# A change to a kernel

A Trainium2 kernel in raw Bass. Each change is traced through the code before it is run; then its result is given, and at the end why.

## The inputs

From the reference program:

~~~python
D_MODEL = 1024
BATCH = 1
SEQ = 512
DEPTH = 2
HEAD_DIM = 64
N_EVEN = (DEPTH + 1) // 2
N_ODD = DEPTH // 2
A_HEADS = D_MODEL // (4 * HEAD_DIM)
B_HEADS = D_MODEL // (2 * HEAD_DIM)
IDX_HEADS = 8
IDX_DIM = 64
TOPK_MAX = 256
C_HEADS = D_MODEL // HEAD_DIM
C_KV_HEADS = C_HEADS // 4
WINDOW = 128
FFN_HIDDEN = ((8 * D_MODEL // 3 + 255) // 256) * 256
Q_BLOCK = 128
NORM_EPS = 1e-6
EVEN_SIZES = (A_HEADS * 2 * HEAD_DIM,
              A_HEADS * 2 * HEAD_DIM,
              A_HEADS * 2 * HEAD_DIM,
              B_HEADS * HEAD_DIM,
              HEAD_DIM,
              HEAD_DIM,
              IDX_HEADS * IDX_DIM,
              IDX_DIM,
              IDX_HEADS)
EVEN_COLS = sum(EVEN_SIZES)
ODD_SIZES = (C_HEADS * HEAD_DIM, C_KV_HEADS * HEAD_DIM, C_KV_HEADS * HEAD_DIM)
ODD_COLS = sum(ODD_SIZES)
N_MIXERS = 2
N_A_LAYERS = (DEPTH + N_MIXERS - 1) // N_MIXERS
N_B_LAYERS = DEPTH // N_MIXERS
SSM_EXPAND = 2
D_INNER = SSM_EXPAND * D_MODEL
def setup_inputs(seed=0):
    out = dict(first_inputs(seed))
    for name, value in second_inputs(seed + 1).items():
        if name != "x":
            out[name + "_2"] = value
    return out
def setup_inputs(seed=0):
    import zlib
    import numpy as np
    out = dict(_drawn_inputs(seed))
    spreads = {}
    factors = {'norm_mix': 2.715,
     'norm_ffn': 4.725,
     'qn_a': 8.0,
     'kn_a': 8.0,
     'lam_q1': 5.867,
     'lam_k1': 8.0,
     'lam_q2': 5.776,
     'lam_k2': 8.0,
     'subln_a': 8.0,
     'qn_b': 8.0,
     'kn_b': 8.0,
     'qn_c': 8.0,
     'kn_c': 8.0,
     'sinks_c': 45.48,
     'cv_norm_2': 68.178,
     'cv_b_pw1_2': 162.968,
     'cv_dw_b_2': 200.0,
     'cv_ln_b_2': 114.229,
     'cv_b_pw2_2': 83.731,
     'ssm_norm_2': 5.618,
     'ssm_conv_b_2': 8.0,
     'ssm_d_2': 57.224,
     'ssm_gate_norm_2': 8.0,
     'cv_ln_g_2': 48.234,
     'ffn_norm_2': 6.909}
    for name, (base, spread) in spreads.items():
        noise = np.random.default_rng([zlib.crc32(name.encode()), seed]).standard_normal(out[name].shape)
        drawn = base * np.exp(spread * noise) if base else spread * noise
        out[name] = __import__('jax').numpy.asarray(drawn.astype(out[name].dtype))
    for name, factor in factors.items():
        out[name] = (out[name] * factor).astype(out[name].dtype)
    return out
~~~

## The kernel

This version passes the check below. Parts that the changes do not touch are left out, as marked.

~~~python
import math
from contextlib import ExitStack
import concourse.bass as bass
from concourse import mybir
ALU = mybir.AluOpType
ACT = mybir.ActivationFunctionType
AX_X = mybir.AxisListType.X
F32 = mybir.dt.float32
F32R = mybir.dt.float32r
P = 128
S = 512
NT = S // P
D = 1024
DC = D // P
HD = 64
# ... lines 16 to 18 left out
SLOT_K = 8
A_HEADS, B_HEADS, I_HEADS, C_HEADS, KV_HEADS = 4, 8, 8, 16, 4
# ... lines 21 to 24 left out
HPG = MH // MG
NCONV = 24
TAPS = 31
PE_TAPS = [7, 7, 7, 7, 7, 7, 12, 13]
POOL_TAPS = [4, 4, 4, 4, 4, 4, 5, 5]
# ... lines 30 to 41 left out
    at, out = 0, {}
# ... lines 43 to 47 left out
SLOT = slot_bases(8)
ROWS = {}
def stack_rows():
    at = 0
# ... lines 52 to 55 left out
    at = 128
# ... lines 57 to 63 left out
    at = 256
# ... lines 65 to 100 left out
def build(nc, t, out, sublayers=8):
    with ExitStack() as ctx:
        def sem(name):
            return ctx.enter_context(nc.semaphore(name))
# ... lines 105 to 123 left out
        ident = place("ident", [P, P])
# ... lines 125 to 128 left out
        after = place("after", [P, P])
# ... lines 130 to 137 left out
        qk_gain = place("qk_gain", [P, 6])
# ... lines 139 to 146 left out
        root = [place(f"root{j}", [P, S]) for j in range(2)]
        least = place("least", [P, 2, C_HEADS])
        total = place("total", [P, 2, C_HEADS])
        pinv = place("pinv", [P, C_HEADS])
# ... lines 151 to 156 left out
        def in_big(name, shape, kb, dt=F32):
            nbytes = 4
            for n in shape[1:]:
                nbytes *= n
            assert kb * KB + nbytes <= big_size, name
            return place(name, shape, dt, offset=big + int(kb * KB))
        x_tok = in_big("x_tok", [P, NT, D], 0)
        rows = in_big("rows", [P, NSTACK, P], 16)
        lam_row = in_big("lam_row", [1, 4, HD], 20)
        lam_prod = in_big("lam_prod", [1, 2, HD], 21)
# ... lines 167 to 178 left out
        bv = in_big("bv", [P, NT, HD], 44)
# ... lines 180 to 192 left out
        subln_col = place("subln_col", [P, 1])
        y_raw = root + sq
        y_power = sink_exp
# ... lines 196 to 210 stand in the diff
        xs_tok = in_big("xs_tok", [P, NT, DI], 32)
        b_tok = [in_big(f"b_tok{j}", [P, NT, P], 64 + 2 * j) for j in range(2)]
        b_cm = [in_big(f"b_cm{j}", [P, S], 68 + 2 * j) for j in range(2)]
# ... lines 214 to 231 left out
        bank = [ctx.enter_context(nc.psum_tensor(f"bank{j}", [P, S], F32)) for j in range(8)]
# ... lines 233 to 335 left out
        o_scored = sem("o_scored")
        o_biased = sem("o_biased")
        o_least = sem("o_least")
        o_exp = sem("o_exp")
        o_sink = sem("o_sink")
        o_sinkexp = sem("o_sinkexp")
# ... lines 342 to 350 stand in the diff
        xg_ready = sem("xg_ready")
        g_scaled = sem("g_scaled")
        s_scaled = sem("s_scaled")
# ... lines 354 to 372 left out
            return False, i, n % 4, P * (i + 1)
        def dsa_turn_banks(i):
            return ([(4, 0), (4, P * (i + 1))] if i < 2 else [(4, 0), (5, 0)])
# ... lines 376 to 382 stand in the diff
            return min(O_FILL, 5 * step // 3)
        def o_ends(step):
            return [7 + f // 8 for f in range(o_upto(step), o_upto(step + 1)) if f % 8 == 7] if step >= 0 else []
        def o_slot(j):
            return (SLOT["odd"] + 3 + (j - 4) // 2, j % 2) if j >= 4 else (SLOT["odd"] + j // 2, j % 2)
# ... lines 388 to 393 stand in the diff
        SCAN_FILL = [20 * s for s in range(13)] + [256, 272, 280, 288, 296, 304]
        OUT_ORDER = [(0, 0), (1, 0), (0, 1), (1, 1), (2, 0), (2, 1), (3, 0), (3, 1)]
        OUT_LAST = [2, 3, 5, 7]
        def scan_parts(s):
            lo, hi = SCAN_FILL[s], SCAN_FILL[s + 1]
            a, b = lo + (hi - lo) * 8 // 20, lo + (hi - lo) * 14 // 20
            return [list(range(lo, a)), list(range(a, b)), list(range(b, hi))]
# ... lines 401 to 416 left out
        ORDER = ["even", "out0", "gu0", "down0", "odd", "out1", "gu1", "down1", "ssm", "ssm_out", "gu2", "down2",
                 "cv", "pw2", "gu3", "down3", "end"]
# ... lines 419 to 435 left out
        H_BASE = {0: 0, 1: 8, 2: 16, 3: 24, 4: 32, 6: 40, "ln": 48, 8: 56}
# ... lines 437 to 458 left out
        def _(sp):
# ... lines 460 to 468 left out
            for j, name in enumerate(["qn_a", "kn_a", "qn_b", "kn_b", "qn_c", "kn_c"]):
                r = ROWS["qk_gain"] + j
                sp.dma_start(rows[r:r + 1, 0, :].rearrange("o (a d) -> o a d", a=2),
                             t[name].unsqueeze(1).to_broadcast([1, 2, HD])).then_inc(params_in, 16)
# ... lines 473 to 511 left out
            def load_swiglu(f):
# ... lines 513 to 522 left out
                with sp.Fori(0, 2) as i:
                    for j in range(6):
                        g, k0 = divmod(j, 3)
# ... lines 526 to 594 left out
        def scan_pool(pool):
# ... lines 596 to 598 left out
            def low_half(d):
                n, m = n0 + 3 + d // 2, d % 2
                half = slice(P * m, P * m + P)
                pool.wait_ge(w_rounded, 2 * n + m + 1)
                pool.tensor_tensor(w_lo[n % 2][:, :, half], w_raw[n % 2][:, :, half], w_hi[n % 2][:, :, half].bitcast(F32),
                                   ALU.subtract).then_inc(w_split, 1)
# ... lines 605 to 614 left out
            def weigh_x(u):
                g, i = divmod(u, NT)
                hd = slice(HPG * g, HPG * g + HPG)
# ... lines 618 to 623 left out
                pool.tensor_tensor(by_head(xdt[u % 2][:]), by_head(x), bc(dt_tok[:, i, hd]), ALU.mult).then_inc(x_weighted, 1)
                pool.wait_ge(x_weighted, u + 1)
                pool.tensor_tensor(by_head(x), by_head(x), bc(dskip_row[:, hd]), ALU.mult).then_inc(skip_done, 1)
# ... lines 627 to 649 left out
        def _(pool):
# ... lines 651 to 655 left out
            then(pool.memset(ident[:], 0.0))
            then(pool.affine_select(out=ident[:], in_=ident[:], compare_op=ALU.not_equal, fill=1.0, base=0,
# ... lines 658 to 660 left out
            then(pool.memset(head_ones[0:HD, 0:HD], 1.0))
            then(pool.memset(head_ones[HD:P, HD:P], 1.0))
# ... lines 663 to 680 left out
            def odd_units():
                n0, U = SLOT["odd"], O_UNITS
                def low_half(j):
                    n, m = o_slot(j)
                    n += 2
                    half = slice(P * m, P * m + P)
# ... lines 687 to 701 stand in the diff
                for m in range(2):
                    half = slice(width // 2 * m, width // 2 * m + width // 2)
                    pool.wait_ge(w_rounded, n * 2 + (m + 1))
                    pool.tensor_tensor(w_lo[parity][:, 0:nk, half], w_raw[parity][:, 0:nk, half],
                                       w_hi[parity][:, 0:nk, half].bitcast(F32), ALU.subtract).then_inc(w_split, 1)
            taps_in = [0]
            def pool_taps(c):
                tap = lambda k: cols[:, ROWS["dw_w"] + DC * k + c:ROWS["dw_w"] + DC * k + c + 1]
                acc = sq[c % 2]
                k0 = TAPS - POOL_TAPS[c]
# ... lines 712 to 716 left out
                pool.tensor_scalar(acc[:], u_pad[:, c, k0:k0 + S], tap(k0), None, ALU.mult).then_inc(own_tap_in, 1)
                taps_in[0] += 1
                for k in range(k0 + 1, TAPS):
# ... lines 720 to 723 left out
                    ins = pool.tensor_tensor(acc[:], acc[:], part[:], ALU.add)
# ... lines 725 to 728 left out
            def attention():
# ... lines 730 to 740 left out
                def scale_y(k):
                    y = y_raw[k][:].rearrange("p (h e) -> p h e", e=P)
                    pool.wait_ge(yb_inverse, 1)
                    pool.tensor_tensor(y, y, y_power[:, 4 * k:4 * k + 4].unsqueeze(2).to_broadcast([P, 4, P]), ALU.mult
                                       ).then_inc(yb_scaled, 1)
# ... lines 746 to 760 left out
                    pool_taps(n - SLOT["cv"] - 4)
# ... lines 762 to 775 left out
        def ssm_pe(pe, take, freed, one_cm, slot_cm, h_chunk, follows):
# ... lines 777 to 784 left out
            def turn(d):
                kind, g, r, c = dense(d)
                pe.wait_ge(conv_silu, 6 * g + r + 1)
                take(3, conv_copied, 5 * g + r + 1)
                src = tmp[d % 2] if kind == "x" else b_cm[g % 2]
                for i in range(NT):
                    ins = pe.transpose(bank[3][:, P * i:P * i + P], src[:, P * i:P * i + P], ident[:])
                ins.then_inc(conv_turned, 1)
            def piece(d, f):
# ... lines 794 to 816 left out
                else:
                    hi, lo = w_hi[n % 2][:, f, P * m:P * m + P], w_lo[n % 2][:, f, P * m:P * m + P]
                    if kind == "out":
                        s_hi, s_lo, last = gh[:, f, :, :], gl[:, f, :, :], False
                    else:
                        s_hi, s_lo, last = h_hi[:, f, :], h_lo[:, f, :], f == SLOT_K - 1
# ... lines 823 to 908 left out
            for j, (m, k) in enumerate(OUT_ORDER):
# ... lines 910 to 914 left out
                slot_cm(n, n % 2, lambda c: gh[:, c, :, :], lambda c: gl[:, c, :, :], dst, k0=SLOT_K * k,
                        first=k == 0, last=k == 1)
            assert follows(5) == 5
        def odd_pe(pe, take, slot_cm, half_cm, slot_tok, h_chunk):
            n0, U = SLOT["odd"], O_UNITS
# ... lines 920 to 923 left out
            def query_part(f):
                j, k = 7 + f // 8, f % 8
                n, m = o_slot(j)
                b = O_BANK[j]
# ... lines 928 to 930 left out
                hi, lo = w_hi[n % 2][:, k, P * m:P * m + P], w_lo[n % 2][:, k, P * m:P * m + P]
                pe.matmul(bank[b][:], hi, h_hi[:, k, :], start=k == 0, stop=False)
                pe.matmul(bank[b][:], hi, h_lo[:, k, :], start=False, stop=False)
                ins = pe.matmul(bank[b][:], lo, h_hi[:, k, :], start=False, stop=k == SLOT_K - 1)
                if k == SLOT_K - 1:
                    ins.then_inc(w_used, 1)
# ... lines 937 to 976 stand in the diff
                half_cm(n0 + 1, j - 2, take(O_BANK[j], o_normed, j + 1))
                sums(j - 2)
            for m in range(2):
# ... lines 980 to 982 left out
            half_cm(n0 + 3, 0, take(O_BANK[4], o_normed, 5))
            sums(3)
            half_cm(n0 + 3, 1, take(O_BANK[5], o_normed, 6))
# ... lines 986 to 1009 stand in the diff
                pe.wait_ge(glu_done, c + 1)
                pe.wait_ge(diag_ready, c + 1)
                take(6 + c % 2, taps_done, c + 1)
# ... lines 1013 to 1023 left out
            for j in range(4):
                for q, by in enumerate((glu_done, sig_done)):
                    dst = [take(2 * q + m, by, 2 * j + m + 1) for m in range(2)]
                    slot_cm(n0 + 2 * j + q, (n0 + 2 * j + q) % 2, lambda k: h_hi[:, k, :], lambda k: h_lo[:, k, :], dst,
                            before=h_chunk(6) if j == 0 and q == 0 else None)
# ... lines 1029 to 1042 left out
            out_project(SLOT["pw2"], 56, lambda k: ln_hi[:, k, :], lambda k: ln_lo[:, k, :],
                        before=lambda k: pe.wait_ge(h_ready, H_BASE["ln"] + k + 1), then_norm=follows(7))
        @block.tensor
        def _(pe):
            freed = [None] * 8
            def take(b, by, count):
                if freed[b] is not None:
                    pe.wait_ge(*freed[b])
                freed[b] = (by, count)
                return bank[b]
            def slot_cm(n, parity, src_hi, src_lo, dst, nk=SLOT_K, k0=0, first=True, last=True, before=None, widths=(P, P)):
                def three(m, k):
                    hi, lo = w_hi[parity][:, k, P * m:P * m + P], w_lo[parity][:, k, P * m:P * m + P]
# ... lines 1056 to 1071 left out
            def half_cm(n, m, dst):
                pe.wait_ge(w_split, 2 * n + m + 1)
                for k in range(SLOT_K):
                    hi, lo = w_hi[n % 2][:, k, P * m:P * m + P], w_lo[n % 2][:, k, P * m:P * m + P]
# ... lines 1076 to 1079 left out
            def one_cm(n, dst, before=None, middle=None):
                pe.wait_ge(w_split, 2 * n + 2)
                for k in range(SLOT_K):
# ... lines 1083 to 1086 left out
                    hi, lo = w_hi[n % 2][:, k, 0:P], w_lo[n % 2][:, k, 0:P]
# ... lines 1088 to 1160 left out
            pe.transpose(bank[5][:, 0:n], rows[0:n, 0, :], ident[0:n, 0:n]).then_inc(rows_t, 1)
# ... lines 1162 to 1186 left out
            def project(parts, nh, base_slot, qk_sq0, qk_root0, qk0, plain0, after_slot=None, mid_slot=None):
# ... lines 1188 to 1195 left out
                for s, part in enumerate(parts):
                    n = base_slot + s
                    banks = (chunk % 4, (chunk + 1) % 4)
                    before = h_chunk(nh) if s == 0 else None
# ... lines 1200 to 1245 left out
            def out_project(base_slot, x_base, src_hi, src_lo, kslots=1, before=None, then_norm=None):
                for m in range(4):
# ... lines 1248 to 1251 left out
                    for k in range(kslots):
                        n = base_slot + kslots * m + k
                        slot_cm(n, n % 2, src_hi, src_lo, dst, k0=SLOT_K * k, first=k == 0, last=k == kslots - 1,
                                before=before if m == 0 else None)
# ... lines 1256 to 1258 left out
            def swiglu(f, nh, then_norm):
# ... lines 1260 to 1279 left out
                def down_step(i, waits):
                    for g in range(2):
# ... lines 1282 to 1286 left out
                        for k0 in range(3):
                            j = 3 * g + k0
                            if m == 0:
                                pe.wait_ge(a_ready, m0 + min(8 * k0 + 8, FC) + AHEAD)
# ... lines 1291 to 1299 left out
            def attention():
                pe.wait_ge(qk_normed, 13)
                pe.wait_ge(plain_copied, 11)
                def scores(n):
# ... lines 1304 to 1308 left out
                    for t_ in range(2):
                        lo = HD * t_
# ... lines 1311 to 1313 left out
                def turn(n):
                    diff, i, q, w = att_unit(n)
                    pe.wait_ge(p_scaled, n + 1)
                    src = prob[n % 3]
                    if diff:
                        take(4, pt_copied, n + 1)
                        for j in range(i + 1):
                            ins = pe.transpose(bank[4][:, P * j:P * j + P], src[:, 0, P * j:P * j + P], ident[:])
                    else:
                        places = dsa_turn_banks(i)
                        for b in sorted({b for b, _ in places}):
                            take(b, pt_copied, n + 1)
                        for t_, (b, at) in enumerate(places):
                            for j in range(i + 1):
                                ins = pe.transpose(bank[b][:, at + P * j:at + P * j + P], src[:, t_, P * j:P * j + P], ident[:])
                    ins.then_inc(p_turned, 1)
# ... lines 1330 to 1348 left out
                def tile_back(k):
                    pe.wait_ge(yb_scaled, k + 1)
                    take(5, yb_ready, k + 1)
                    for c in range(4):
                        ins = pe.transpose(bank[5][:, P * c:P * c + P], y_raw[k][:, P * c:P * c + P], ident[:])
                    ins.then_inc(y_turned, 1)
                for s in range(ATT_STEPS):
# ... lines 1356 to 1366 left out
                    if s in (27, 29, 31, 33):
                        tile_back((s - 27) // 2)
                    if s % 3 < 2 and s // 3 < ADA_BLOCKS - ADA_PROJ:
                        for half in range(2):
                            ada_rows(2 * (ADA_PROJ + s // 3) + s % 3, half)
            def index_scores(v):
# ... lines 1373 to 1376 left out
                lo = HD * (h % 2)
                pe.matmul(bank[b][:, 0:w], iq[lo:lo + HD, h // 2, P * i:P * i + P], ik[lo:lo + HD, 0:w],
# ... lines 1379 to 1393 left out
            follows = lambda k: k if n_sub > k else 8
            out_project(SLOT["out0"], 8, lambda k: h_hi[:, k, :], lambda k: h_lo[:, k, :],
                        before=lambda k: pe.wait_ge(yb_ready if k < 4 else y_ready, 4), then_norm=follows(1))
            if n_sub > 1:
                swiglu(0, 1, follows(2))
# ... lines 1399 to 1405 stand in the diff
                ssm_pe(pe, take, freed, one_cm, slot_cm, h_chunk, follows)
            if n_sub > 5:
                swiglu(2, 5, follows(6))
            if n_sub > 6:
                cv_pe(pe, take, freed, slot_cm, h_chunk, out_project, follows)
            if n_sub > 7:
                swiglu(3, 7, 8)
            for c in range(DC):
                pe.wait_ge(h_scaled, h_made() + c + 1)
                take(c % 4, out_copied, c + 1)
                for i in range(NT):
                    ins = pe.transpose(bank[c % 4][:, P * i:P * i + P], stage[c % 4][:, P * i:P * i + P], ident[:])
                ins.then_inc(out_t, 1)
        def ssm_act(act, round_half):
# ... lines 1420 to 1423 left out
            act.activation(root[0][:], bank[7][:], ACT.Copy).then_inc(dt_cm_in, 1)
# ... lines 1425 to 1438 left out
            def copy_out(d):
# ... lines 1440 to 1444 left out
                act.activation(out_, bank[3][:].rearrange("p (i q) -> p i q", q=P), ACT.Copy).then_inc(conv_copied, 1)
# ... lines 1446 to 1506 left out
        def odd_act(act, round_half):
            n0, U = SLOT["odd"], O_UNITS
            def square(j):
# ... lines 1510 to 1513 left out
                act.activation(sq[j % 2][:], bank[O_BANK[j]][:], ACT.Square).then_inc(o_squared, 1)
                round_half(n + 2, m)
            def root_of(j):
# ... lines 1517 to 1519 left out
                act.activation(root[j % 2][:], bank[2][:], ACT.Sqrt, bias=eps_col[1e-6][:], scale=1.0 / HD).then_inc(o_root, 1)
            def prob_exp(u):
                hp, i, w = o_tile(u)
                act.wait_ge(o_least, u + 1)
                if u >= 4:
                    act.wait_ge(o_turned, u - 3)
                for t_ in range(2):
                    c = (2 * u + t_) % 32
                    act.activation(o_prob[u % 4][:, w * t_:w * t_ + w], o_neg[u % 3][:, w * t_:w * t_ + w], ACT.Exp, scale=-1.0,
                                   bias=least[:, c // 16, c % 16:c % 16 + 1],
                                   accum_out=total[:, c // 16, c % 16:c % 16 + 1]).then_inc(o_exp, 1)
                act.wait_ge(o_sink, u + 1)
                c = 2 * (u % 8)
                act.activation(sink_exp[:, c:c + 2], sink_exp[:, c:c + 2], ACT.Exp).then_inc(o_sinkexp, 1)
# ... lines 1534 to 1550 stand in the diff
            root_of(0)
            square(3)
            root_of(1)
            for m in range(2):
                act.wait_ge(w_used, 2 * (n0 + 2) + m + 1)
                act.activation(cv[:, 2 * m:2 * m + 2, :], bank[5 + m][:].rearrange("p (i w) -> p i w", i=2), ACT.Copy
# ... lines 1557 to 1559 left out
            root_of(2)
            square(4)
            root_of(3)
            square(5)
# ... lines 1564 to 1574 stand in the diff
                    root_of(6)
                for j in o_ends(s - 1):
                    root_of(j)
                for j in o_ends(s):
                    square(j)
        @block.scalar
        def _(act):
            chain = [0]
            def link(ins):
                chain[0] += 1
                ins.then_inc(act_chain, 1)
                act.wait_ge(act_chain, chain[0])
# ... lines 1587 to 1591 left out
            def round_half(n, m):
# ... lines 1593 to 1595 left out
                half = slice(half_w * m, half_w * m + half_w)
# ... lines 1597 to 1602 left out
                act.activation(w_hi[n % 2][:, 0:nk, half], w_raw[n % 2][:, 0:nk, half], ACT.Copy).then_inc(w_rounded, 1)
# ... lines 1604 to 1609 left out
            def gained(nn, c0, c1):
# ... lines 1611 to 1613 left out
                for c in range(c0, c1):
                    act.activation(h_hi[:, c, :], x_cm[:, c, :], ACT.Copy, scale=col(name, at + c)).then_inc(xg_rounded, 1)
# ... lines 1616 to 1690 left out
            def attention():
                def turned_copy(n):
                    diff, i, q, w = att_unit(n)
                    act.wait_ge(p_turned, n + 1)
                    if diff:
                        if n >= 2:
                            act.wait_ge(pv_done, n - 1)
                        act.activation(prob_t[n % 2][:, 0:w], bank[4][:, 0:w], ACT.Copy).then_inc(pt_copied, 1)
# ... lines 1699 to 1748 left out
            def swiglu(f, nn, then_norm):
                m0, n0 = FC * f, SLOT[f"gu{f}"]
                def round_in_loop(i, j, m):
                    par = (n0 + j) % 2
                    half = slice(P * m, P * m + P)
# ... lines 1754 to 1756 left out
                    act.activation(w_hi[par][:, :, half], w_raw[par][:, :, half], ACT.Copy).then_inc(w_rounded, 1)
# ... lines 1758 to 1777 left out
            def ada_copy(b):
                act.wait_ge(ada_used, 4 * b + 4)
                act.wait_ge(ada_col, b)
                act.activation(ada_row[:], bank[7][:], ACT.Copy).then_inc(ada_copied, 1)
            def ada_take(b):
                act.wait_ge(ada_col, b + 1)
                act.activation(mod[:, 4 * b:4 * b + 4], bank[7][:, 0:4], ACT.Copy).then_inc(ada_added, 1)
            act.wait_ge(cols_ready, 1)
            act.activation(cond[:], col_range("c", 0, DC), ACT.Silu).then_inc(cond_ready, 1)
            for c in range(DC):
                act.wait_ge(x_t, c + 1)
                act.activation(x_cm[:, c, :], bank[c % 4][:], ACT.Copy).then_inc(x_ready, 1)
# ... lines 1790 to 1793 left out
            def even_dest(s, m):
                if s == 0:
                    act.activation(ik[:], bank[1][:], ACT.Copy).then_inc(plain_copied, 1)
                elif s == 1:
                    if m == 0:
                        act.activation(score[:, 0, :], bank[2][:], ACT.Copy).then_inc(bv_cm_in, 1)
# ... lines 1800 to 1832 left out
            follows = lambda k: k if n_sub > k else 8
# ... lines 1834 to 1851 left out
            if n_sub > 6:
# ... lines 1853 to 1860 left out
                for c in range(DC):
                    if c % 2 == 0:
                        round_slots(SLOT["cv"] + c, 1)
                    act.wait_ge(w_used, 2 * (SLOT["cv"] + 2 * (c // 2) + 1) + c % 2 + 1)
# ... lines 1865 to 1879 left out
                for c in range(DC):
# ... lines 1881 to 1884 left out
                    act.activation(ln_hi[:, c, :], stage[c % 4][:], ACT.Copy).then_inc(h_rounded, 1)
# ... lines 1886 to 1890 left out
        def ssm_dve(dve, link):
# ... lines 1892 to 1894 left out
            dve.tensor_tensor(dt_tok[:], bank[6][:].rearrange("p (i w) -> p i w", i=NT)[:, :, P - MH:P], bc_tile(dtb_row[:]),
                              ALU.add).then_inc(dt_step, 1)
# ... lines 1897 to 1933 left out
            def weights(u):
                for q in range(2):
# ... lines 1936 to 1938 left out
                    dve.tensor_tensor(e, e, cb_mask[u % 2][:].unsqueeze(1).to_broadcast([P, 4, P]), ALU.mult).then_inc(mix_ready, 1)
# ... lines 1940 to 1953 left out
            def carry_state(u):
# ... lines 1955 to 1964 left out
                else:
                    dve.tensor_tensor(state[:], state[:], bank[4][:], ALU.add).then_inc(st_done, 1)
# ... lines 1967 to 1972 left out
            def scale_y(u):
                g, i = divmod(u, NT)
                y, col_ = xs_tok[:, i, S * g:S * g + S], stat[:, u % 4:u % 4 + 1]
                dve.wait_ge(yg_root, u + 1)
                link(dve.reciprocal(col_, col_))
                dve.tensor_scalar(y, y, col_, None, ALU.mult).then_inc(ys_scaled, 1)
# ... lines 1979 to 2007 left out
        def cv_dve(dve, link):
            n0 = SLOT["cv"]
            pad = TAPS - 1
            link(dve.memset(u_pad[:, :, 0:pad], 0.0))
            def own_taps(c):
                v = v_cm[:, c, :]
                tap = lambda k: cols[:, ROWS["dw_w"] + DC * k + c:ROWS["dw_w"] + DC * k + c + 1]
                k0 = PE_TAPS[c]
                acc = bank[5]
                k1 = TAPS - POOL_TAPS[c]
                link(dve.tensor_scalar(acc[:], u_pad[:, c, k0:k0 + S], tap(k0), col("cv_dw_b", c), ALU.mult, ALU.add))
                for k in range(k0 + 1, k1):
                    link(dve.scalar_tensor_tensor(out=acc[:] if k < k1 - 1 else v, in0=u_pad[:, c, k:k + S], scalar=tap(k),
                                                  in1=acc[:], op0=ALU.mult, op1=ALU.add))
                dve.wait_ge(pool_taps_done, c + 1)
                link(dve.tensor_tensor(v, sq[c % 2][:], v, ALU.add))
                dve.wait_ge(pe_taps_done, c + 1)
                dve.tensor_tensor(v, bank[6 + c % 2][:], v, ALU.add).then_inc(taps_done, 1)
            def glu_pair(j):
                for c in (2 * j, 2 * j + 1):
                    dve.wait_ge(sig_done, c + 1)
                    dve.scalar_tensor_tensor(out=u_pad[:, c, pad:pad + S], in0=bank[c % 2][:], scalar=col("cv_b_pw1", c),
                                             in1=tmp[c % 2][:], op0=ALU.add, op1=ALU.mult).then_inc(glu_done, 1)
# ... lines 2031 to 2038 left out
            for c in range(DC):
                dve.scalar_tensor_tensor(out=v_cm[:, c, :], in0=bank[4][:], scalar=-1.0 / D, in1=v_cm[:, c, :],
                                         op0=ALU.mult, op1=ALU.add).then_inc(centred, 1)
            dve.wait_ge(centred, DC)
# ... lines 2043 to 2059 stand in the diff
                ins.then_inc(o_normed, 1)
            def least_of(u):
                hp, i, w = o_tile(u)
                dist_i = dist_win[:] if i else dist_win[:, P:2 * P]
                neg = o_neg[u % 3]
                dve.wait_ge(o_scored, u + 1)
                if u >= 3:
# ... lines 2067 to 2073 stand in the diff
                lc = least[:, c // 16, c % 16:c % 16 + 2]
                link(dve.tensor_reduce(lc, neg[:, 0:2 * w].rearrange("p (t k) -> p t k", t=2), AX_X, ALU.min))
                dve.tensor_tensor(lc, lc, neg_sink[:, 2 * hp:2 * hp + 2], ALU.min).then_inc(o_least, 1)
# ... lines 2077 to 2101 stand in the diff
                    normed(j)
        @block.vector
        def _(dve):
            chain = [0]
            def link(ins):
                chain[0] += 1
                ins.then_inc(dve_chain, 1)
                dve.wait_ge(dve_chain, chain[0])
            def rinv_recip(nn):
                dve.wait_ge(root_done, ROOT_BASE[f"n{nn}"] + 1)
                dve.reciprocal(norm_col[:], norm_col[:]).then_inc(rinv_ready, 1)
# ... lines 2113 to 2117 left out
            def rinv(name, job=0):
                r = ROOT_BASE[name] + job
                dve.wait_ge(root_done, r + 1)
                dve.reciprocal(root[r % 2][:], root[r % 2][:]).then_inc(rinv_ready, 1)
                dve.wait_ge(rinv_ready, r + 1)
                return root[r % 2]
# ... lines 2124 to 2169 left out
            def qk_norm(j, r, b, g, dst):
                dve.wait_ge(root_done, r + 1)
                dve.reciprocal(root[r % 2][:], root[r % 2][:]).then_inc(rinv_ready, 1)
# ... lines 2173 to 2175 left out
            def add_squares(nn, c0, c1):
                for c in range(max(c0, 1), min(c1, DC - 1)):
# ... lines 2178 to 2180 left out
                    dve.tensor_tensor(tmp[0][:], tmp[0][:], sq[c % 2][:], ALU.add).then_inc(x_sq_added, 1)
            def gained_low(nn, c0, c1):
                name, at = NORM_GAIN[nn]
                for c in range(c0, c1):
                    dve.wait_ge(xg_rounded, DC * LATE[nn] + c + 1)
                    dve.scalar_tensor_tensor(out=h_lo[:, c, :], in0=x_cm[:, c, :], scalar=col(name, at + c),
                                             in1=h_hi[:, c, :].bitcast(F32), op0=ALU.mult, op1=ALU.subtract).then_inc(xg_ready, 1)
            def x_add(x0, gates, then_norm, bias=False, last_slots=lambda m: 0):
                for m in range(4):
                    if m >= 1:
                        add_squares(then_norm, 2 * m - 2, 2 * m)
                    for q in range(2):
                        c = 2 * m + q
                        dve.wait_ge(w_used, 2 * last_slots(m) + q + 1)
                        dve.scalar_tensor_tensor(out=x_cm[:, c, :], in0=bank[c % 4][:], scalar=gates(c), in1=x_cm[:, c, :],
                                                 op0=ALU.add if bias else ALU.mult, op1=ALU.add).then_inc(x_ready, 1)
# ... lines 2197 to 2199 left out
            def swiglu(f, gate, nn=None):
# ... lines 2201 to 2229 left out
                then_norm = 2 * f + 2
                for m in range(4):
                    if m >= 1:
                        add_squares(then_norm, 2 * m - 2, 2 * m)
                    for q in range(2):
                        c = 2 * m + q
                        dve.wait_ge(w_used, 2 * (n0 + 3 * m + 2) + q + 1)
                        if gate is None:
                            dve.tensor_tensor(x_cm[:, c, :], bank[c % 4][:], x_cm[:, c, :], ALU.add).then_inc(x_ready, 1)
                        else:
                            dve.scalar_tensor_tensor(out=x_cm[:, c, :], in0=bank[c % 4][:], scalar=mod[:, gate + c:gate + c + 1],
                                                     in1=x_cm[:, c, :], op0=ALU.mult, op1=ALU.add).then_inc(x_ready, 1)
# ... lines 2242 to 2256 left out
                ins = dve.tensor_scalar(qk_gain[:, j:j + 1], col("qk_gain", j), -(HD ** -0.5) if j % 2 == 0 else 1.0, None,
                                        ALU.mult)
            link(ins)
            def later_params():
# ... lines 2261 to 2264 left out
                dve.tensor_reduce(lam_sum[:], lam_prod[:], AX_X, ALU.add).then_inc(lam_s, 1)
                dve.wait_ge(lam_s, 3)
                link(dve.tensor_tensor(lam_val[:], lam_exp[0:1, 1:2], lam_exp[0:1, 0:1], ALU.subtract))
                dve.tensor_scalar(lam_val[:], lam_val[:], -LAM_INIT, None, ALU.add).then_inc(lam_s, 1)
# ... lines 2269 to 2342 left out
            def attention():
# ... lines 2344 to 2360 left out
                def invert(n):
                    diff = att_unit(n)[0]
                    dve.wait_ge(exp_done, 2 * n + 2)
                    c, e = 2 * (n % 16), 2 * (n % 8)
                    ins = dve.reciprocal(pinv[:, e:e + 2], total[:, c // 16, c % 16:c % 16 + 2])
                    if diff:
                        link(ins)
                        ins = dve.tensor_tensor(pinv[:, e + 1:e + 2], pinv[:, e + 1:e + 2], neg_lam[:], ALU.mult)
                    ins.then_inc(r_ready, 1)
# ... lines 2370 to 2373 left out
                def back_low(k):
                    dve.wait_ge(yb_rounded, k + 1)
                    hd = h_hi[:, 0:4, P * k:P * k + P].bitcast(F32)
# ... lines 2377 to 2460 left out
~~~

## The check

Each version is built for the chip and then run in the instruction-level simulator with its race detector on. The run must end, and the outputs must be finite and agree with the reference within bounds. A version can fail by a data race, a semaphore race, a deadlock, NaN or inf, wrong values, a read of memory that it has not written, or a refusal by the build. The simulator fills memory that was never written with NaN and refuses most reads of bytes that still belong to an earlier tile.

## Change 1, to the kernel above

~~~diff
--- before.py
+++ after.py
@@ -196,15 +196,13 @@
         top8 = place("top8", [P, 8])
         assert base[0] <= nc.sbuf_usable_end
         cq = in_big("cq", [P, 8, S], 0)
-        kz = in_big("kz", [P, KV_HEADS, 2, S], 16)
+        ck = in_big("ck", [P, KV_HEADS, S], 16)
         cv = in_big("cv", [P, NT, 2 * P], 32)
         oy_hi = in_big("oy_hi", [P, 8, S], 0, F32R)
         oy_lo = in_big("oy_lo", [P, 8, S], 36, F32R)
         o_neg = [in_big(f"o_neg{j}", [P, S], 52 + 2 * j) for j in range(3)]
         o_prob = [in_big(f"o_prob{j}", [P, S], 58 + 2 * j) for j in range(4)]
-        o_pt = [in_big(f"o_pt{j}", [P, S], 66 + 2 * j) for j in range(3)]
-        o_ytok = [in_big(f"o_ytok{j}", [P, P], 72 + 0.5 * j) for j in range(3)]
-        o_ywide = [in_big(f"o_ywide{j}", [P, P], 74 + 0.5 * j) for j in range(3)]
+        o_pt = [in_big(f"o_pt{i}", [P, 2, 2, 2, P], 66 + 4 * i) for i in range(NT)]
         a_hi = in_big("a_hi", [P, FC, S], 0, F32R)
         a_lo = in_big("a_lo", [P, FC, S], FC * S * 4 / KB, F32R)
         z_tok = in_big("z_tok", [P, NT, DI], 0)
@@ -342,9 +340,8 @@
         o_turned = sem("o_turned")
         o_ptcopied = sem("o_ptcopied")
         o_weighed = sem("o_weighed")
-        o_yscaled = sem("o_yscaled")
-        o_back = sem("o_back")
-        o_ywide_in = sem("o_ywide_in")
+        o_inverse = sem("o_inverse")
+        o_evened = sem("o_evened")
         o_yhi = sem("o_yhi")
         o_ylow = sem("o_ylow")
         xg_rounded = sem("xg_rounded")
@@ -376,7 +373,7 @@
         XR = {nn: DC * nn for nn in range(8)}
         XR[8] = DC * sublayers
         n_sub = sublayers
-        O_BANK = (0, 1, 3, 4, 0, 1, 7, 0, 1, 0, 1, 0)
+        O_BANK = (0, 1, 3, 4, 0, 1, 5, 0, 1, 0, 1, 0)
         O_UNITS = NT * C_HEADS // 2
         O_FILL = 8 * 5
         def o_upto(step):
@@ -388,6 +385,12 @@
         def o_tile(u):
             hp, i = divmod(u, NT)
             return hp, i, P * (2 if i else 1)
+        O_LAG = 3
+        def o_tail(u):
+            hp, i, w = o_tile(u)
+            return hp % 2 == 1, hp // 2, i, w
+        def o_score_banks(u):
+            return (3, 4) if u % 2 == 0 else (6, 7)
         U_SCAN = NT * MG
         SCAN_STEPS = U_SCAN + 2
         PROLOGUE = 6
@@ -687,15 +690,15 @@
                     pool.wait_ge(w_rounded, 2 * n + m + 1)
                     pool.tensor_tensor(w_lo[n % 2][:, :, half], w_raw[n % 2][:, :, half], w_hi[n % 2][:, :, half].bitcast(F32),
                                        ALU.subtract).then_inc(w_split, 1)
-                def low_y(u):
+                def even_out(u):
                     hp, i, w = o_tile(u)
-                    pool.wait_ge(o_yhi, u + 1)
-                    pool.tensor_tensor(oy_lo[:, hp, P * i:P * i + P], o_ywide[u % 3][:],
-                                       oy_hi[:, hp, P * i:P * i + P].bitcast(F32), ALU.subtract).then_inc(o_ylow, 1)
+                    e = 2 * (u % 8)
+                    p = o_prob[u % 4][:, 0:2 * w].rearrange("p (t k) -> p t k", t=2)
+                    pool.wait_ge(o_inverse, u + 1)
+                    pool.tensor_tensor(p, p, pinv[:, e:e + 2].unsqueeze(2).to_broadcast([P, 2, w]), ALU.mult).then_inc(o_evened, 1)
                 low_half(6)
-                for s in range(U + 7):
-                    if s >= 7:
-                        low_y(s - 7)
+                for s in range(U):
+                    even_out(s)
                     for j in o_ends(s):
                         low_half(j)
             def low_part(n, parity, nk, width):
@@ -937,40 +940,33 @@
             def scores(u):
                 hp, i, w = o_tile(u)
                 k0 = P * max(i - 1, 0)
-                b = 3 + u % 2
                 pe.wait_ge(o_normed, 5 + hp)
-                take(b, o_biased, u + 1)
-                pe.matmul(bank[b][:, 0:2 * w].rearrange("p (t k) -> p t k", t=2), cq[:, hp, P * i:P * i + P],
-                          kz[:, hp // 2, :, k0:k0 + w], start=True, stop=True).then_inc(o_scored, 1)
+                for b in o_score_banks(u):
+                    take(b, o_biased, u + 1)
+                for t_, b in enumerate(o_score_banks(u)):
+                    lo = HD * t_
+                    ins = pe.matmul(bank[b][:, 0:w], cq[lo:lo + HD, hp, P * i:P * i + P], ck[lo:lo + HD, hp // 2, k0:k0 + w],
+                                    start=True, stop=True)
+                ins.then_inc(o_scored, 1)
             def turn(u):
                 hp, i, w = o_tile(u)
-                pe.wait_ge(o_exp, 2 * u + 2)
+                pe.wait_ge(o_evened, u + 1)
                 take(5, o_ptcopied, u + 1)
                 for q in range(2 * w // P):
                     ins = pe.transpose(bank[5][:, P * q:P * q + P], o_prob[u % 4][:, P * q:P * q + P], ident[:])
                 ins.then_inc(o_turned, 1)
             def weigh(u):
-                hp, i, w = o_tile(u)
-                b, nb = 6, w // P
+                last, g, i, w = o_tail(u)
+                if not last:
+                    return
+                nb = w // P
                 pe.wait_ge(o_ptcopied, u + 1)
-                if u == 0:
-                    take(b, o_yscaled, U)
-                else:
-                    pe.wait_ge(o_yscaled, u)
-                for t_ in range(2):
-                    for q in range(nb):
-                        at = P * (nb * t_ + q)
-                        ins = pe.matmul(bank[b][:, HD * t_:HD * t_ + HD], o_pt[u % 3][:, at:at + P],
-                                        cv[:, i + 1 - nb + q, HD * (hp // 2):HD * (hp // 2) + HD],
-                                        start=q == 0, stop=q == nb - 1)
+                take(2, o_ylow, NT * g + i + 1)
+                for q in range(nb):
+                    for t_ in range(2):
+                        ins = pe.matmul(bank[2][HD * t_:HD * t_ + HD, 0:2 * P], cv[:, i + 1 - nb + q, HD * g:HD * g + HD],
+                                        o_pt[i][:, q, t_].rearrange("p h q -> p (h q)"), start=q == 0, stop=q == nb - 1)
                 ins.then_inc(o_weighed, 1)
-            def tile_back(u):
-                pe.wait_ge(o_yscaled, u + 1)
-                if u == 0:
-                    take(7, o_ywide_in, U)
-                else:
-                    pe.wait_ge(o_ywide_in, u)
-                pe.transpose(bank[7][:, 0:P], o_ytok[u % 3][:], ident[:]).then_inc(o_back, 1)
             slot_cm(n0, n0 % 2, lambda k: h_hi[:, k, :], lambda k: h_lo[:, k, :],
                     [take(O_BANK[j], o_normed, j + 1) for j in range(2)], before=h_chunk(2))
             for j in (2, 3):
@@ -986,24 +982,22 @@
             sums(4)
             half_cm(n0 + 4, 0, take(O_BANK[6], o_normed, 7))
             sums(5)
-            for s in range(U + 6):
+            for s in range(U + O_LAG + 1):
                 fill = list(range(o_upto(s), o_upto(s + 1)))
                 if s < U:
                     scores(s)
                 for f in fill[:1]:
                     query_part(f)
-                if 2 <= s < U + 2:
-                    turn(s - 2)
+                if O_LAG <= s < U + O_LAG:
+                    turn(s - O_LAG)
                 for f in fill[1:]:
                     query_part(f)
-                if 4 <= s < U + 4:
-                    weigh(s - 4)
-                if s >= 6 and s < U + 6:
-                    tile_back(s - 6)
                 if s == 0:
                     sums(6)
                 for j in o_ends(s - 1):
                     sums(j)
+                if O_LAG + 1 <= s < U + O_LAG + 1:
+                    weigh(s - O_LAG - 1)
         def cv_pe(pe, take, freed, slot_cm, h_chunk, out_project, follows):
             n0 = SLOT["cv"]
             def conv_taps(c):
@@ -1399,7 +1393,7 @@
             if n_sub > 2:
                 odd_pe(pe, take, slot_cm, half_cm, slot_tok, h_chunk)
                 out_project(SLOT["out1"], 24, lambda k: oy_hi[:, k, :], lambda k: oy_lo[:, k, :],
-                            before=lambda k: pe.wait_ge(o_ylow, 4 * k + 4), then_norm=follows(3))
+                            before=lambda k: pe.wait_ge(o_ylow, NT * (k // 2) + NT), then_norm=follows(3))
             if n_sub > 3:
                 swiglu(1, 3, follows(4))
             if n_sub > 4:
@@ -1534,17 +1528,17 @@
             def copy_turned(u):
                 hp, i, w = o_tile(u)
                 act.wait_ge(o_turned, u + 1)
-                if u >= 3:
-                    act.wait_ge(o_weighed, u - 2)
-                act.activation(o_pt[u % 3][:, 0:2 * w], bank[5][:, 0:2 * w], ACT.Copy).then_inc(o_ptcopied, 1)
+                if hp >= 2:
+                    act.wait_ge(o_weighed, NT * (hp // 2 - 1) + i + 1)
+                act.activation(o_pt[i][:, 0:w // P, :, hp % 2, :].rearrange("p b t q -> p t b q"),
+                               bank[5][:, 0:2 * w].rearrange("p (t b q) -> p t b q", t=2, q=P), ACT.Copy).then_inc(o_ptcopied, 1)
             def round_y(u):
-                hp, i, w = o_tile(u)
-                act.wait_ge(o_back, u + 1)
-                if u >= 3:
-                    act.wait_ge(o_ylow, u - 2)
-                act.activation(o_ywide[u % 3][:], bank[7][:, 0:P], ACT.Copy).then_inc(o_ywide_in, 1)
-                act.wait_ge(o_ywide_in, u + 1)
-                act.activation(oy_hi[:, hp, P * i:P * i + P], o_ywide[u % 3][:], ACT.Copy).then_inc(o_yhi, 1)
+                last, g, i, w = o_tail(u)
+                if not last:
+                    return
+                act.wait_ge(o_weighed, NT * g + i + 1)
+                act.activation(oy_hi[:, 2 * g:2 * g + 2, P * i:P * i + P], bank[2][:, 0:2 * P].rearrange("p (h q) -> p h q", q=P),
+                               ACT.Copy).then_inc(o_yhi, 1)
             square(0)
             square(1)
             square(2)
@@ -1564,11 +1558,11 @@
             root_of(4)
             square(6)
             root_of(5)
-            for s in range(U + 7):
-                if s >= 7:
-                    round_y(s - 7)
-                if 2 <= s < U + 2:
-                    copy_turned(s - 2)
+            for s in range(U + O_LAG + 1):
+                if O_LAG <= s < U + O_LAG:
+                    copy_turned(s - O_LAG)
+                if s >= O_LAG + 1:
+                    round_y(s - O_LAG - 1)
                 if s < U:
                     prob_exp(s)
                 if s == 0:
@@ -2043,17 +2037,13 @@
         def odd_dve(dve, link):
             U = O_UNITS
             slope = [2.0 ** (-8.0 * (h + 1) / C_HEADS) for h in range(C_HEADS)]
-            dve.memset(kz[0:HD, :, 1, :], 0.0)
-            link(dve.memset(kz[HD:P, :, 0, :], 0.0))
             def normed(j):
                 b = O_BANK[j]
                 dve.wait_ge(o_root, j + 1)
                 link(dve.reciprocal(root[j % 2][:], root[j % 2][:]))
                 if j < KV_HEADS:
-                    for half in range(2):
-                        rows_ = slice(HD * half, HD * half + HD)
-                        ins = dve.scalar_tensor_tensor(out=kz[rows_, j, half, :], in0=bank[b][rows_, :], scalar=qk_gain[rows_, 5:6],
-                                                       in1=root[j % 2][rows_, :], op0=ALU.mult, op1=ALU.mult)
+                    ins = dve.scalar_tensor_tensor(out=ck[:, j, :], in0=bank[b][:], scalar=qk_gain[:, 5:6], in1=root[j % 2][:],
+                                                   op0=ALU.mult, op1=ALU.mult)
                 else:
                     ins = dve.scalar_tensor_tensor(out=cq[:, j - 4, :], in0=bank[b][:], scalar=qk_gain[:, 4:5], in1=root[j % 2][:],
                                                    op0=ALU.mult, op1=ALU.mult)
@@ -2067,7 +2057,7 @@
                     dve.wait_ge(o_exp, 2 * (u - 3) + 2)
                 for t_ in range(2):
                     ins = dve.scalar_tensor_tensor(out=neg[:, w * t_:w * t_ + w], in0=dist_i, scalar=slope[2 * hp + t_],
-                                                   in1=bank[3 + u % 2][:, w * t_:w * t_ + w], op0=ALU.mult, op1=ALU.add)
+                                                   in1=bank[o_score_banks(u)[t_]][:, 0:w], op0=ALU.mult, op1=ALU.add)
                 ins.then_inc(o_biased, 1)
                 dve.wait_ge(o_biased, u + 1)
                 c = (2 * u) % 32
@@ -2077,25 +2067,29 @@
                 dve.wait_ge(o_least, u + 1)
                 dve.tensor_tensor(sink_exp[:, 2 * (u % 8):2 * (u % 8) + 2], lc, sink_row[:, 2 * hp:2 * hp + 2], ALU.add
                                   ).then_inc(o_sink, 1)
-            def scale_y(u):
+            def invert(u):
                 c, e = (2 * u) % 32, 2 * (u % 8)
                 tt = total[:, c // 16, c % 16:c % 16 + 2]
                 dve.wait_ge(o_sinkexp, u + 1)
                 link(dve.tensor_tensor(tt, tt, sink_exp[:, e:e + 2], ALU.add))
-                link(dve.reciprocal(pinv[:, e:e + 2], tt))
-                dve.wait_ge(o_weighed, u + 1)
-                if u >= 3:
-                    dve.wait_ge(o_back, u - 2)
-                dve.tensor_tensor(o_ytok[u % 3][:].rearrange("p (h e) -> p h e", e=HD),
-                                  bank[6][:, 0:P].rearrange("p (h e) -> p h e", e=HD),
-                                  pinv[:, e:e + 2].unsqueeze(2).to_broadcast([P, 2, HD]), ALU.mult).then_inc(o_yscaled, 1)
+                dve.reciprocal(pinv[:, e:e + 2], tt).then_inc(o_inverse, 1)
+            def low_y(u):
+                last, g, i, w = o_tail(u)
+                if not last:
+                    return
+                dve.wait_ge(o_yhi, NT * g + i + 1)
+                hd = slice(2 * g, 2 * g + 2)
+                dve.tensor_tensor(oy_lo[:, hd, P * i:P * i + P], bank[2][:, 0:2 * P].rearrange("p (h q) -> p h q", q=P),
+                                  oy_hi[:, hd, P * i:P * i + P].bitcast(F32), ALU.subtract).then_inc(o_ylow, 1)
             for j in range(6):
                 normed(j)
-            for s in range(U + 5):
-                if s >= 5:
-                    scale_y(s - 5)
+            for s in range(U + O_LAG + 1):
                 if s < U:
                     least_of(s)
+                if s >= O_LAG + 1:
+                    low_y(s - O_LAG - 1)
+                if 1 <= s < U + 1:
+                    invert(s - 1)
                 if s == 1:
                     normed(6)
                 for j in o_ends(s - 2):
~~~

### Trace

1. Hunks in order.
- Buffers: `kz` becomes `ck` at 16 KB; `o_pt` becomes four [P,2,2,2,P] tiles from 66 KB; `o_ytok` and `o_ywide` go.
- Semaphores: `o_yscaled`, `o_back`, `o_ywide_in` go; `o_inverse`, `o_evened` come.
- `O_BANK[6]` changes from 7 to 5; `O_LAG`, `o_tail`, `o_score_banks` are new.
- Pool: `low_y` is replaced by `even_out`, which scales `o_prob` by `pinv`.
- PE: `scores` uses bank pair (3,4) or (6,7) with K=64; `turn` waits on `o_evened`; `weigh` runs on odd `hp` only, into bank 2; `tile_back` goes.
- PE loop: lag 3, with `sums` before `weigh`.
- out1: new `o_ylow` threshold.
- ACT: `copy_turned`, `round_y` and their loop change.
- DVE: the kz memsets go; `normed` writes `ck`; `invert` and `low_y` replace `scale_y`; loop order changes.

2. Space. One `o_pt` tile is 8·128·4 = 4096 B, so the four cover 66 to 82 KB. FC = 2816/128 = 22, and `a_hi` plus `a_lo` already need 2·22·512·4 = 88 KB under the `in_big` assert. `ck` is 4·512·4 = 8 KB, 16 to 24 KB, below `cv` at 32. `o_neg` 52 to 58 and `o_prob` 58 to 66 do not meet `o_pt`. Space fits.

3. Does `ck` hold what `kz` held? The old code wrote `kz[rows_, j, half, :]` from `bank[b][rows_, :]` for each half; the other halves were zeros so that K=128 selected one head. The new K=64 slices `cq[lo:lo+HD, ...]` and `ck[lo:lo+HD, ...]` select the same rows. `normed` now fills all 128 rows, so no memset is needed and nothing unwritten is read.

4. The two score matmuls lie in different row tiles (start partitions 0 and 64). The Trainium skill's PSUM page says different row tiles may not write one bank at the same time. Here `for t_, b in enumerate(o_score_banks(u))` sends them to separate banks, and each is at most 256 columns. Both banks are taken before the first matmul, and `least_of` reads `bank[o_score_banks(u)[t_]][:, 0:w]` before the last read raises `o_biased`. That closes.

5. Layout of the weighted sum. `o_prob` is (t, block, key) after slicing by P, and `bank[5]` is read as "p (t b q)". `copy_turned` writes `o_pt[i][:, 0:nb, :, hp % 2, :]` permuted to (t, b, q), so `o_pt[i][:, q, t_]` is [P, h, query], 256 contiguous columns. The stationary `cv[:, i+1-nb+q, HD*g:...]` is [128 keys, 64]. Output rows HD·t, columns (h, query), match `oy_hi[:, 2*g:2*g+2, ...]`. For u=0, nb=1 and block 0; for i=3, blocks 2 and 3. The `start` on t=0 covers quadrants 0-1 and on t=1 quadrants 2-3, so the interleaved groups do not clear each other.

6. `oy_hi` shares 0 to 16 KB with `cq`. The write for (g, i) follows `o_weighed`, hence both `scores` of hp 2g and 2g+1 at that i. Later `normed` calls write other `hp` chunks. No conflict.

7. Reuse around `even_out`. `invert(u)` waits `o_sinkexp` u+1; Pool waits `o_inverse` u+1; PE waits `o_evened` u+1; ACT rewrites `o_prob` only after `o_turned` u-3. `pinv` has eight unit slots: `invert(u+8)` needs the ACT exponent of u+8, which needs `o_turned` u+5, hence `o_evened` u+5. Ordered. Pool touches only SBUF.

8. `o_pt[i]` reuse: hp=2, i=0 waits `o_weighed` NT·0+1 = 1, the weigh of u=4, which consumed hp 0 and 1. For hp=3, i=0, it waits 1 again and writes the other h half. Good. Final tail count is 4·4 = 16, matching out1's largest threshold `NT * (7 // 2) + NT` = 16.

9. Bank 5: after the `cv` copies it takes query chunk 6, then `turn(0)` at s=3. `sums(6)` on PE at s=0, `root_of(6)` on ACT at s=0 and `normed(6)` on DVE at s=1 free it first. No cycle there.

10. Bank 2 now has two users. `root_of(j)` reads `bank[2][:]` and raises `o_root`; `weigh` does `take(2, o_ylow, NT * g + i + 1)`. The body of `sums` is left out, but it must produce what `root_of` reads in bank 2. Can a `sums` and a tail `weigh` fall in one step? With `5 * step // 3`: f=7 falls in step 4 (6 to 8), f=15 in step 9 (15 to 16), f=23 in step 14 (23 to 25), f=31 in step 19 (31 to 33), f=39 in step 23 (38 to 40). So PE's `for j in o_ends(s - 1): sums(j)` runs at s = 5, 10, 15, 20, 24. `weigh(s-4)` there is u = 1, 6, 11, 16, 20, with hp = 0, 1, 2, 4, 5. Tails are u=6 (s=10) and u=20 (s=24).

11. Run up to s=10. `sums(7)` at s=5 meets no tail, so `root_of(7)` on ACT step 5 frees the bank. `weigh(4)` at s=8 is the first tail; `round_y(4)` and `low_y(4)` in step 8 free bank 2, and `weigh(5)` at s=9 follows with `o_ylow` 1. At s=10 PE issues `turn(7)`, then `sums(8)`, which can proceed once unit 5 has raised `o_ylow` to 2 in ACT and DVE step 9. Then comes `weigh(6)`.

12. Before overwriting bank 2, `weigh(6)` needs the read of chunk 8's sums: `root_of(8)`, `o_root` 9. ACT step 10 runs `copy_turned(7)`, then `round_y(6)`, whose line is `act.wait_ge(o_weighed, NT * g + i + 1)` = 3 for g=0, i=2. Only `weigh(6)` supplies that third increment. `root_of(8)` stands later in the same ACT step, after `prob_exp(10)`. So PE waits for `root_of(8)` through the bank's release, while ACT sits in front of `root_of(8)` waiting for `weigh(6)`. The cycle has two members and depends on no timing.

13. Could another engine break it? DVE's `low_y(6)` waits `o_yhi` 3, which ACT cannot raise; Pool raises neither semaphore. If the hidden `sums` recorded no release on bank 2, `weigh(6)` would instead overwrite the sums before `root_of(8)` reads them, also a failure. But `take` is the bank discipline on every printed user, and `o_root` is what ends the read.

14. Weighing: layout, space, aliasing and the other semaphores hold. The certain fault is the crossed order of `sums`/`weigh` on PE against `round_y`/`root_of` on ACT at step 10, recurring at step 24 had it been reached. The forecast is a hang with PE and ACT waiting on each other.

Verdict before the run: it deadlocks (chance of passing: 4 in 100).

### Result

The version deadlocked.

~~~text
DeadlockException: Deadlock detected!
simulate(): machine quiescent with 37 timeline(s) still parked — deadlock:
  core 0 I-1285: parked on SemWait { wait: SyncWait { sync_type: semaphore, id: 228, ant_name: Some("o_inverse"), wait_mode: sem_ge_imm, wait_value: Some(10), wait_reg: None }, receive_overhead_ns: 35 }
  core 0 I-13166: parked on SemWait { wait: SyncWait { sync_type: semaphore, id: 227, ant_name: Some("o_weighed"), wait_mode: sem_ge_imm, wait_value: Some(3), wait_reg: None }, receive_overhead_ns: 8 }
  core 0 I-15886: parked on SemWait { wait: SyncWait { sync_type: semaphore, id: 230, ant_name: Some("o_yhi"), wait_mode: sem_ge_imm, wait_value: Some(3), wait_reg: None }, receive_overhead_ns: 7 }
[cut]
~~~

## Trying a fix

Step 12 found this fault. The scalar engine's `round_y(6)` is parked on `o_weighed` 3, the vector engine's `low_y(6)` on `o_yhi` 3, and Pool's `even_out(9)` on `o_inverse` 10 behind it. The matrix engine's line is cut. Issuing `weigh` before `sums` matches the scalar engine's order.

~~~diff
--- before.py
+++ after.py
@@ -995,8 +995,8 @@
                 if s == 0:
                     sums(6)
+                if O_LAG + 1 <= s < U + O_LAG + 1:
+                    weigh(s - O_LAG - 1)
                 for j in o_ends(s - 1):
                     sums(j)
-                if O_LAG + 1 <= s < U + O_LAG + 1:
-                    weigh(s - O_LAG - 1)
         def cv_pe(pe, take, freed, slot_cm, h_chunk, out_project, follows):
             n0 = SLOT["cv"]
~~~

At s = 10 `weigh(6)` needs only `o_ylow` 2, `round_y(6)` and `low_y(6)` follow, and `sums(8)` then waits for `o_ylow` 3 before `root_of(8)`. Step 24 behaves alike with `weigh(20)` and `sums(11)`; the other three sums meet no tail. The risk is that the left-out body of `sums` does not use `take`, or that the rest of the change, never run past unit 9, holds a second fault. Passing is likely. Chance of passing: 84 in 100.

The patched version passed the check.

The patched version passed, though not on a chip. The patch cures the fault: both engines now take the tail before the query sums. It delays `sums(8)` and `sums(11)` until bank 2 is released, as the left-out `sums` likely enforces through `take`. By the printed lines, placing `root_of` before `round_y` on ACT should also mend it. The forecast's "needs only `o_ylow` 2" leaves out a wait: `weigh(6)` also waits on `o_ptcopied` 7, which `copy_turned(6)` raises in ACT step 9. The forecast's "never run past unit 9" is wrong: `scores(10)` and `least_of(10)` precede the parked waits.

## Why change 1 failed

The rule comes from the code: one engine's waits are met in program order, and a shared bank passes on only when its previous reader has run. Before the change, `weigh` wrote bank 6 and `round_y` read bank 7, so neither order touched bank 2, which served the query sums. A chip (not run) would hang too, since the waits form a cycle at any timing.

The trace in hindsight. The forecast of a deadlock was right, and by the real cause. Step 12 decided it. Step 10's table recounts correctly. Step 12's hold on bank 2 rested on the left-out body of `sums`, and step 13 said so; the deadlock settles that doubt against the overwrite branch. The second meeting, at step 24, was not reached in the failing version; the repair covers it as well. The failing run stopped too early to settle the steps on layout, but the patched version keeps those lines and passes.

To carry over. When a change moves a result into a PSUM bank that already serves another periodic job, list the steps where both jobs fall together and check that the consuming engine takes them in the same order as the producing engine.
